# A change to a kernel

A Trainium2 kernel in raw Bass. Each change is traced through the code before it is run; then its result is given, and at the end why.

## The inputs

From the reference program:

~~~python
D_MODEL = 2048
BATCH = 1
SEQ = 256
DEPTH = 2
N_MIXERS = 2
PLE_DIM = 256
CONV_K = 31
FFN_CONV_K = 3
D_FF = 5632
DIFF_HEAD_DIM = 128
DIFF_HEADS = D_MODEL // (2 * DIFF_HEAD_DIM)
Q_BLOCK = 128
N_CONV_LAYERS = (DEPTH + 1) // 2
N_ATTN_LAYERS = DEPTH // 2
RMS_EPS = 1e-6
LN_EPS = 1e-5
MASK_VALUE = -1e30
kernel_name = "hybrid_conformer_conv_diff_attn_convffn"
_drawn_inputs = setup_inputs
def setup_inputs(seed: int = 0) -> dict:
    key = jax.random.key(seed)
    ks = jax.random.split(key, 32)
    D, F, dh = D_MODEL, D_FF, DIFF_HEAD_DIM
    na, nb = N_CONV_LAYERS, N_ATTN_LAYERS
    nrm = lambda k, shape, s: jax.random.normal(k, shape, jnp.float32) * s
    gain = lambda k, shape: 1.0 + 0.05 * jax.random.normal(k, shape, jnp.float32)
    return {
        "x": nrm(ks[0], (BATCH, SEQ, D), 1.0),
        "p": nrm(ks[1], (DEPTH, BATCH, SEQ, PLE_DIM), 1.0),
        "pre_mix_g": gain(ks[2], (DEPTH, D)),
        "post_mix_g": gain(ks[3], (DEPTH, D)),
        "conv_w_pw1": nrm(ks[4], (na, D, 2 * D), D ** -0.5),
        "conv_b_pw1": nrm(ks[5], (na, 2 * D), 0.02),
        "conv_w_dw": nrm(ks[6], (na, CONV_K, D), CONV_K ** -0.5),
        "conv_b_dw": nrm(ks[7], (na, D), 0.02),
        "conv_ln_g": gain(ks[8], (na, D)),
        "conv_ln_b": nrm(ks[9], (na, D), 0.02),
        "conv_w_pw2": nrm(ks[10], (na, D, D), D ** -0.5),
        "conv_b_pw2": nrm(ks[11], (na, D), 0.02),
        "attn_w_qkv": nrm(ks[12], (nb, D, 3 * D), D ** -0.5),
        "attn_lambda_q1": nrm(ks[13], (nb, dh), 0.1),
        "attn_lambda_k1": nrm(ks[14], (nb, dh), 0.1),
        "attn_lambda_q2": nrm(ks[15], (nb, dh), 0.1),
        "attn_lambda_k2": nrm(ks[16], (nb, dh), 0.1),
        "attn_subln_g": gain(ks[17], (nb, 2 * dh)),
        "attn_w_o": nrm(ks[18], (nb, D, D), D ** -0.5),
        "pre_ffn_g": gain(ks[19], (DEPTH, D)),
        "post_ffn_g": gain(ks[20], (DEPTH, D)),
        "ffn_w_in": nrm(ks[21], (DEPTH, D, 2 * F), D ** -0.5),
        "ffn_w_dw": nrm(ks[22], (DEPTH, FFN_CONV_K, 2 * F), FFN_CONV_K ** -0.5),
        "ffn_w_out": nrm(ks[23], (DEPTH, F, D), F ** -0.5),
        "ple_pre_g": gain(ks[24], (DEPTH, D)),
        "ple_w_gate": nrm(ks[25], (DEPTH, D, D), D ** -0.5),
        "ple_b_gate": nrm(ks[26], (DEPTH, D), 0.02),
        "ple_w_proj": nrm(ks[27], (DEPTH, PLE_DIM, D), PLE_DIM ** -0.5),
        "ple_post_g": gain(ks[28], (DEPTH, D)),
    }
def setup_inputs(seed=0):
    import zlib
    import numpy as np
    out = dict(_drawn_inputs(seed))
    spreads = {}
    factors = {'attn_lambda_q1': 64.0,
     'attn_lambda_k1': 54.752,
     'attn_subln_g': 2.691,
     'ple_pre_g': 4.48,
     'ple_b_gate': 24.143,
     'attn_lambda_q2': 6.281,
     'attn_lambda_k2': 6.853}
    for name, (base, spread) in spreads.items():
        noise = np.random.default_rng([zlib.crc32(name.encode()), seed]).standard_normal(out[name].shape)
        drawn = base * np.exp(spread * noise) if base else spread * noise
        out[name] = __import__('jax').numpy.asarray(drawn.astype(out[name].dtype))
    for name, factor in factors.items():
        out[name] = (out[name] * factor).astype(out[name].dtype)
    return out
~~~

## The kernel

This version passes the check below. Parts that the changes do not touch are left out, as marked.

~~~python
import math
from contextlib import ExitStack
import concourse.bass as bass
from concourse import mybir
F32 = mybir.dt.float32
F32R = mybir.dt.float32r
ALU = mybir.AluOpType
ACT = mybir.ActivationFunctionType
AX_X = mybir.AxisListType.X
P = 128
RING = 4
UNIT_KT = 2
UNIT_N = 512
PAIR_N = UNIT_N // 2
# ... lines 15 to 17 left out
class Tally:
    def __init__(self, sem):
        self.sem, self.n, self.loop = sem, 0, None
# ... lines 21 to 23 left out
    def value(self):
        return self.n if self.loop is None else self.loop[0] * self.loop[1] + self.n
# ... lines 26 to 33 left out
def trunk(nc, t, out):
    D = t["x"].shape[2]
    T = t["x"].shape[1]
    FF = t["ffn_w_out"].shape[1]
    DEPTH = t["p"].shape[0]
    PLE = t["p"].shape[3]
# ... lines 40 to 43 left out
    KT = D // P
    FT = FF // P
    HALVES = T // P
    NC = D // UNIT_N
    UPC = KT // UNIT_KT
    FUPC = FT // UNIT_KT
    PIECES = NC * HALVES
# ... lines 51 to 53 left out
    CH_GLU, CH_FFN, CH_QK = D // PAIR_N, FF // PAIR_N, D // PAIR_N
    ACT_PAIRS = 5
    PE_TAPS = 14
    WARM_UP, WARM = 6, 5
    GRING = 12
# ... lines 59 to 68 stand in the diff
        UNITS += units
    made_before, chunks = {}, 0
    for name in place:
# ... lines 72 to 78 stand in the diff
    HNORM = {"mix0": 0, "ffn0": 1, "ple0": 2, "mix1": 3, "ffn1": 4, "ple1": 5}
    BLOCKS, PV_LAG = HEADS * HALVES, 6
# ... lines 81 to 86 left out
    arena = -(-nc.sbuf_base // 32) * 32
    SLOT = 4096
    top = [arena + 4 * FT * 2 * T]
    nbytes = lambda shape: 4 * math.prod(shape[1:])
# ... lines 91 to 95 left out
    x_at = top[0]
# ... lines 97 to 101 left out
    ident = sb("ident", [P, P])
    ones = sb("ones", [P, P])
    p_rows = sb("p_rows", [P, HALVES, PLE])
    p_x = sb("p_x", [P, PLE // P, 2, T], F32R)
    stat = sb("stat", [P, HALVES, NC])
    hstat = sb("hstat", [P, HALVES, NC])
# ... lines 108 to 130 left out
    for layer in range(DEPTH):
# ... lines 132 to 142 left out
    def tenant(at, name, shape, dt=F32):
        assert at % 32 == 0
        return nc.alloc_sbuf_tensor_at(name, shape, dt, offset=at)
# ... lines 146 to 169 left out
    y_kept = tenant(x_at + nbytes([P, KT, T]), "y_kept", [P, PIECES, UNIT_N])
    x32 = tenant(x_at, "x32", [P, KT, T])
    xn = tenant(x_at + nbytes([P, KT, T]), "xn", [P, KT, T])
# ... lines 173 to 178 stand in the diff
    qk = tenant(arena, "qk", [P, HEADS, 4, T])
    v_sb = tenant(arena + 8 * SLOT, "v_sb", [P, HALVES, D])
    w_t = tenant(arena + 12 * SLOT, "w_t", [P, HEADS, 3, P])
    lam_rows = tenant(arena + 12 * SLOT, "lam_rows", [P, 4, P])
    score = tenant(arena + 15 * SLOT, "score", [P, 2, 2, T])
# ... lines 184 to 190 stand in the diff
            return ctx.enter_context(nc.semaphore(name))
        ps = ctx.enter_context(nc.psum_tensor("ps", [P, 8, UNIT_N], F32))
        tiles = ps[:].rearrange("p b (k t) -> p (b k) t", t=T)
# ... lines 194 to 197 left out
        units_used = sem("units_used")
        set_free = sem("set_free")
        consts_landed = {name: sem(f"consts_landed_{name}") for name in ("first", "second", "pool")}
        x_landed = [sem(f"x_landed{c}") for c in range(NC)]
        p_landed = sem("p_landed")
# ... lines 203 to 209 left out
        hstats_done = sem("hstats_done")
        var_ready = sem("var_ready")
        rstd_ready = sem("rstd_ready")
# ... lines 213 to 216 left out
        rstd_all_ready = sem("rstd_all_ready")
        p_turned = sem("p_turned")
        p_hi = sem("p_hi")
        p_ready = sem("p_ready")
        stats_done = sem("stats_done")
        h_updated = sem("h_updated")
# ... lines 223 to 228 stand in the diff
        x32_ready = sem("x32_ready")
        xn_ready = sem("xn_ready")
        glu_scaled = sem("glu_scaled")
        glu_done = sem("glu_done")
# ... lines 233 to 255 left out
        mid_hi = sem("mid_hi")
        mid_ready = sem("mid_ready")
# ... lines 258 to 263 stand in the diff
        sig_done = sem("sig_done")
# ... lines 265 to 276 left out
        lam_exps = sem("lam_exps")
# ... lines 278 to 284 stand in the diff
        def used(u):
            return u + RING
# ... lines 287 to 295 left out
        def wait_chunk(engine, name, c, half, units):
# ... lines 297 to 306 left out
        def glu_slot(u):
            return SLOT_OF[u % GRING]
# ... lines 309 to 324 left out
        def _(sp):
# ... lines 326 to 329 left out
            def token_stage(name, w, units, chunks_per_loop=1):
                wv = w.rearrange("(k p) n -> p k n", p=P)
                with sp.Fori(0, w.shape[1] // (UNIT_N * chunks_per_loop)) as i:
                    for n in range(chunks_per_loop * units):
                        cc, j = divmod(n, units)
                        u = place[name] + n
                        columns = bass.ds(i * (chunks_per_loop * UNIT_N) + cc * UNIT_N, UNIT_N)
                        load(i, chunks_per_loop * units, u,
                             [(raw[:, u % RING, q], wv[:, UNIT_KT * j + q, columns]) for q in range(UNIT_KT)])
            def feature_stage(name, w, blocks, chunks):
                wv = w.rearrange("(k p) (b n) -> p k b n", p=P, b=blocks)
# ... lines 341 to 347 left out
            def projection(layer, name, chunks):
                wv = t["ple_w_proj"][layer].rearrange("(k p) n -> p k n", p=P)
                for c in chunks:
# ... lines 351 to 356 stand in the diff
                if u >= GRING:
                    sp.wait_ge(glu_used, u - GRING + 1)
                for b in range(2):
                    sp.dma_start(wg[:, glu_slot(u), :, PAIR_N * b:PAIR_N * (b + 1)],
                                 wv[:, UNIT_KT * j:UNIT_KT * (j + 1), b, PAIR_N * c:PAIR_N * (c + 1)]).then_inc(glu_landed[glu_slot(u)], 16)
            rows = t["x"][0].rearrange("(h p) n -> p h n", p=P)
            def load_x(c):
                for n in range(2):
# ... lines 365 to 375 stand in the diff
                    sp.wait_ge(glu_used, max(n for n in range(CH_GLU * UPC) if glu_slot(n) == u) + 1)
                load(None, 0, u, [(raw[:, u % RING, q], wv[:, UNIT_KT * u + q, 0:UNIT_N]) for q in range(UNIT_KT)])
# ... lines 378 to 382 left out
            for layer in range(DEPTH):
# ... lines 384 to 391 left out
                wv = t["ple_w_gate"][layer].rearrange("(k p) n -> p k n", p=P)
# ... lines 393 to 397 left out
            for n in range(PIECES):
                c, half, columns = piece(n)
                sp.wait_ge(h_updated, PIECES * ADD["ple1"] + n + 1)
                sp.dma_start(rows[:, half, columns], h[:, half, columns]).then_inc(out_stored, 16)
            sp.wait_ge(out_stored, 16 * PIECES)
        @block.gpsimd
        def _(pool):
            nc.gpsimd.memset(ident[:], 0.0).then_inc(pool_consts, 1)
# ... lines 406 to 411 left out
            nc.gpsimd.memset(inv_d[:], 1.0 / D).then_inc(pool_consts, 1)
            load_constants(pool, "second")
            pool.wait_ge(x_landed[1], 32)
            load_constants(pool, "pool")
            rows_of_p = lambda layer: t["p"][layer, 0].rearrange("(h p) n -> p h n", p=P)
            powers = [0]
            def power(dst, src, n):
                powers[0] += 1
                pool.wait_ge(var_ready, powers[0])
                nc.gpsimd.tensor_tensor(dst, src, minus_half[:, 0:n], ALU.pow).then_inc(rstd_ready, 1)
# ... lines 422 to 424 left out
                pool.dma_start(bias[:], src.partition_broadcast(P)).then_inc(bias_landed, 16)
            pool.wait_ge(pool_consts, 6)
            power(rstd[:], meansq[:], HALVES)
            pool.wait_ge(glu_used, UPC)
            pool.dma_start(p_rows[:], rows_of_p(0)).then_inc(p_landed, 16)
            load_gain(t["post_mix_g"][0])
# ... lines 431 to 441 stand in the diff
                    pool.wait_ge(h_updated, PIECES * (ADD["ple0"] + 1))
# ... lines 443 to 452 left out
                if layer == 0:
                    pool.wait_ge(p_turned, 1)
                    pool.dma_start(p_rows[:], rows_of_p(1)).then_inc(p_landed, 16)
# ... lines 456 to 465 stand in the diff
                power(rstd[:], meansq[:], HALVES)
                power(rstd[:], meansq[:], HALVES)
        @block.scalar
        def _(act):
            act.sem_inc(stats_done, 1)
            act.sem_inc(hstats_done, 1)
            def split(i, per, first, n):
                for u in range(first, first + n):
                    act.wait_ge(landed[u % RING], plus(i, 32 * per // RING, 32 * (u // RING + 1)))
                    act.wait_ge(units_used, plus(i, per, slot_free(u)))
                    nc.scalar.copy(w_hi[:, u % RING], raw[:, u % RING]).then_inc(hi_split, 1)
# ... lines 477 to 483 left out
            def h_squares(norm, add=None, pieces=range(PIECES)):
                for n in pieces:
                    c, half, columns = piece(n)
                    if add is None:
                        act.wait_ge(x_landed[c], 32)
                    else:
                        act.wait_ge(h_updated, PIECES * ADD[add] + n + 1)
                    act.wait_ge(hstats_done, PIECES * HNORM[norm] + n + 1)
                    nc.scalar.activation(h_sink[:], h[:, half, columns], ACT.Square,
                                         accum_out=hstat[:, half, c:c + 1]).then_inc(hstats_done, 1)
            def x_high(left, scale, kts=range(KT)):
                for kt in kts:
                    if kt % 4 == 0:
                        act.wait_ge(turned, PIECES * (LEFT[left] - 1) + kt // 2 + 2)
                    nc.scalar.activation(x[:, kt, 0], tiles[:, turned_at(left, kt)], ACT.Copy, scale=scale(kt)).then_inc(x_hi, 1)
# ... lines 499 to 511 left out
            def new_h_behind(add, left, scale, first, project):
# ... lines 513 to 526 left out
            def keep_rstd(n, bank=6):
                act.wait_ge(spread, n)
                nc.scalar.copy(rstd_all[:], ps[:, bank, 0:T]).then_inc(rstd_all_ready, 1)
            def keep_columns(some):
                for g in some:
# ... lines 532 to 535 left out
                    nc.scalar.copy(dst[:, first:first + rows], ps[:, bank, at:at + rows]).then_inc(cols_ready, 1)
            keep_columns(range(1))
            h_squares("mix0", pieces=range(PIECES - HALVES))
            keep_columns(range(1, 2))
            h_squares("mix0", pieces=range(PIECES - HALVES, PIECES))
            keep_rstd(1, 4)
            keep_columns(range(2, len(groups)))
            act.wait_ge(cols_ready, len(groups))
            def gate_of(p):
                c, q = divmod(p, 2)
                if c:
# ... lines 547 to 578 left out
            for p in range(PAIRS):
                gate_of(p)
                first_taps(p)
                if p == 2:
                    square(0)
                    square(1)
# ... lines 585 to 590 stand in the diff
                if 3 <= p < PAIRS - 1:
                    square(p - 1)
                if p == PAIRS - 3:
                    act.wait_ge(glu_used, CH_GLU * UPC - 2 * UPC + 6)
# ... lines 595 to 597 left out
            act.wait_ge(glu_used, CH_GLU * UPC)
            split(None, 0, 1, RING - 1)
            for g in range(KT // 2):
                act.wait_ge(scaled, g + 1)
                for kt in range(2 * g, 2 * g + 2):
# ... lines 603 to 608 stand in the diff
            def token_stage(name, add, biases=False, done=0):
                def post(i, c):
                    end = place[name] + UPC * (c + 1 if i is None else 1 + peeled)
                    def made(half):
                        if biases:
                            act.wait_ge(biased, c * HALVES + (half + 1))
                        else:
                            wait_chunk(act, name, c, half, plus(i, UPC, used(end)))
                    y_squares(c * HALVES + PIECES * ADD[add], lambda half: ps[:, c * HALVES + half], c, made)
                peeled = int(done > 0)
                if done:
# ... lines 620 to 625 stand in the diff
                    def project_early(c):
                        act.wait_ge(units_used, used(place["early1"] + c + 1))
                        nc.scalar.copy(z_early[:, :, UNIT_N * c:UNIT_N * (c + 1)],
                                       ps[:, 4 + 2 * c:6 + 2 * c]).then_inc(early_ready, 1)
                    new_h_behind("ple0", "mix1", lambda kt: col("pre_mix_g", KT + kt), place["qk"], project_early)
                    def qk_chunk(i, c, s, last):
# ... lines 632 to 638 left out
                        act.wait_ge(units_used, plus(i, per, used(first + UPC)))
                        nc.scalar.copy(qk[:, c], ps[:, 4 * s:4 * s + 4, T:2 * T]).then_inc(low_copied, 1)
# ... lines 641 to 660 left out
                    def copy_weights(b):
                        act.wait_ge(wts_turned, b + 1)
                        blocks = slice(0, 1) if b % 2 == 0 else slice(1, 3)
# ... lines 664 to 697 left out
                    token_stage("wo", "mix1", done=2)
                new_h(f"mix{layer}", f"ffn{layer}", lambda kt: col("pre_ffn_g", layer * KT + kt), place[f"up{layer}"])
# ... lines 700 to 708 stand in the diff
                        split(i, per, first + UPC + RING + k, 1)
                    split(i, per, first + 2 * RING, RING)
                    act.wait_ge(units_used, plus(i, per, used(first + UPC)))
                    act.wait_ge(mid_ready, c + (layer * CH_FFN + 1))
                    nc.scalar.copy(ext[:, :, FK - 1:], ps[:, 4 * s:4 * s + 4, T:2 * T]).then_inc(low_copied, 1)
# ... lines 714 to 720 left out
                    act.wait_ge(taps_done, c + (layer * CH_FFN + 1))
# ... lines 722 to 729 left out
                def down_chunk(i, c, cc, last):
                    per, first = 2 * FUPC, place[f"down{layer}"] + FUPC * (c if i is None else cc)
                    split(i, per, first + 2 * RING, FUPC - RING - 1)
                    y_squares(c * HALVES + PIECES * ADD[f"ffn{layer}"], lambda half: ps[:, c * HALVES + half], c,
                              lambda half: wait_chunk(act, f"down{layer}", c, half, plus(i, per, used(first + FUPC))))
# ... lines 735 to 744 left out
                def squares(c):
                    y_squares(c * HALVES + PIECES * ADD[f"ple{layer}"],
                              lambda half: z[:, half, bass.ds(c * UNIT_N, UNIT_N)], c,
# ... lines 748 to 776 stand in the diff
                        squares(c)
                    chunk(i, UPC, place[f"gates{layer}"] + (0 if i is not None else UPC * (c - 1)), post, tail)
# ... lines 779 to 788 left out
        def _(dve):
# ... lines 790 to 793 left out
            stats = [0]
            def split(i, per, first, n):
                for u in range(first, first + n):
                    dve.wait_ge(hi_split, plus(i, per, u + 1))
                    dve.wait_ge(units_used, plus(i, per, slot_free(u)))
                    nc.vector.tensor_tensor(w_lo[:, u % RING], raw[:, u % RING], w_hi[:, u % RING].bitcast(F32),
                                            ALU.subtract).then_inc(split_done, 1)
# ... lines 801 to 807 left out
            def inverse_root(partial, count):
                stats[0] += 1
                step.mark(nc.vector.tensor_reduce(ssum[:], partial[:], AX_X, ALU.add))
                dve.wait_ge(dve_step, step.value())
                nc.vector.tensor_scalar(meansq[:], ssum[:], 1.0 / count, RMS_EPS, ALU.mult, ALU.add).then_inc(var_ready, 1)
            def x_low(left, scale, kts=range(KT)):
                for kt in kts:
                    if kt % 2 == 0:
                        dve.wait_ge(x_hi, KT * LEFT[left] + kt + 2)
                    nc.vector.scalar_tensor_tensor(x[:, kt, 1], tiles[:, turned_at(left, kt)], scale(kt), x[:, kt, 0].bitcast(F32),
                                                   ALU.mult, ALU.subtract).then_inc(x_ready, 1)
# ... lines 819 to 828 left out
            def residual(source, pieces):
                for n in pieces:
                    c, half, columns = piece(n)
                    nc.vector.scalar_tensor_tensor(h[:, half, columns], source(c, half), rstd[:, half:half + 1],
                                                   h[:, half, columns], ALU.mult, ALU.add).then_inc(h_updated, 1)
# ... lines 834 to 846 left out
            def new_h_behind(source, left, scale, first):
# ... lines 848 to 1021 left out
            low_of(5)
# ... lines 1023 to 1028 stand in the diff
                    dve.wait_ge(bias_landed, 16)
                def post(i, c):
                    bank = lambda half: ps[:, c * HALVES + half]
                    if biases:
                        end = place[name] + UPC * (1 + int(done > 0) if i is not None else c + 1)
                        add_bias(c, lambda half: wait_chunk(dve, name, c, half, plus(i, UPC, used(end))), bank, bank)
# ... lines 1035 to 1045 left out
            for layer in range(DEPTH):
                if layer == 1:
# ... lines 1048 to 1112 left out
                    def head_norm(c):
                        dve.wait_ge(rstd_ready, stats[0])
                        dve.wait_ge(o_copied, BPC * (c + 1))
                        for half in range(HALVES):
                            part = hn[:, half, UNIT_N * c:UNIT_N * (c + 1)].rearrange("p (a e) -> p a e", e=2 * DH)
# ... lines 1118 to 1124 stand in the diff
                        if 1 <= a <= BLOCKS:
                            weights(a - 1)
# ... lines 1127 to 1151 left out
                def p_low(layer):
                    dve.wait_ge(p_hi, layer + 1)
# ... lines 1154 to 1160 stand in the diff
                    def ahead(k):
                        split(i, per, first + UPC + RING + k, 1)
# ... lines 1163 to 1173 left out
                    dve.wait_ge(dve_step, step.value())
# ... lines 1175 to 1194 left out
                def down_chunk(i, c, cc, last):
                    per, first = 2 * FUPC, place[f"down{layer}"] + FUPC * (c if i is None else cc)
                    split(i, per, first + 2 * RING, FUPC - RING - 1)
                    dve.wait_ge(gain_landed, 16 * (ADD[f"ffn{layer}"] + 1))
# ... lines 1199 to 1207 left out
                left, first = f"ple{layer}", place[f"gate{layer}"]
# ... lines 1209 to 1233 stand in the diff
                            wait_chunk(dve, f"gate{layer}", 0, half, used(place[f"gate{layer}"] + UPC))
                        else:
                            end = place[f"gates{layer}"] + UPC * (c if i is None else 1)
                            wait_chunk(dve, f"gates{layer}", c - 1, half, plus(i, UPC, used(end)))
                    if i is not None or c:
                        dve.wait_ge(z_done, c * HALVES + PIECES * layer)
                    if i is None and not c:
                        dve.wait_ge(bias_landed, 16 * (layer + 2))
                        dve.wait_ge(gain_landed, 16 * (ADD[f"ple{layer}"] + 1))
# ... lines 1243 to 1250 stand in the diff
                        nc.vector.tensor_tensor(part, part, sig[:, half], ALU.mult).then_inc(z_done, 1)
                    times_gain(c * HALVES + PIECES * ADD[f"ple{layer}"], c,
# ... lines 1253 to 1268 left out
        def _(pe):
            pe.sem_inc(units_used, RING)
            mm = nc.tensor.matmul
# ... lines 1272 to 1278 left out
            def turn_h(add, chunks):
                left = {"ffn0": "ple0", "ffn1": "ple1"}.get(add)
                for c in chunks:
                    for n in range(4 * HALVES):
                        half, kt = (0, n) if n < 4 else (1, n - 4)
                        kt += 4 * c
                        if n == 0:
                            pe.wait_ge(h_updated, PIECES * ADD[add] + HALVES * c + 1)
                        if n == 2:
                            pe.wait_ge(h_updated, PIECES * ADD[add] + HALVES * (c + 1))
                        ins = nc.tensor.transpose(tiles[:, turned_at(left, kt), P * half:P * (half + 1)], h[:, half, P * kt:P * (kt + 1)], ident[:])
                    ins.then_inc(turned, HALVES)
# ... lines 1291 to 1327 left out
            def token_unit(u, bank, kts, operand, start, stop, between=lambda: None):
# ... lines 1329 to 1340 left out
            def token_chunk(i, first, bank, left=None, between=lambda j: None, start_with=4):
                for j in range(UPC):
                    u = first + j
                    if left is not None:
                        pe.wait_ge(x_ready, KT * LEFT[left] + max(2 * j + 2, start_with))
                    pe.wait_ge(split_done, plus(i, UPC, is_split(u)))
                    token_unit(u, bank, (2 * j, 2 * j + 1), x, j == 0, j == UPC - 1)
                    between(j)
            def token_stage(name, left, start_with=4):
                with pe.Fori(0, NC) as i:
                    token_chunk(i, place[name], lambda half: ps[:, i * HALVES + half], left, start_with=start_with)
# ... lines 1352 to 1357 left out
            def turn_x(c):
# ... lines 1359 to 1361 left out
                for kt in range(4 * c, 4 * c + 4):
                    for half in range(HALVES):
                        ins = nc.tensor.transpose(tiles[:, KT // 2 + kt % (KT // 2), P * half:P * (half + 1)],
                                                  h[:, half, P * kt:P * (kt + 1)], ident[:])
                    if kt % 2 == 1:
# ... lines 1367 to 1373 stand in the diff
                        ins = mm(ps[:, 4 * (c % 2) + f, 0:T], wg[:, glu_slot(u), q, P * f:P * (f + 1)], source[:, kt],
                                 start=kt == 0, stop=kt == KT - 1)
                return ins
            def keep_warm(n, bank):
                for _ in range(n):
                    mm(ps[:, bank, 0:P], ident[:], ident[:], start=True, stop=True)
# ... lines 1380 to 1384 left out
            for j in range(UPC):
                pe.wait_ge(x32_ready, UNIT_KT * (j + 1))
# ... lines 1387 to 1394 left out
            for j in range(UPC):
                glu_unit(0, j, (1, 3), x32).then_inc(glu_used, 1)
                if j == 0:
                    pe.wait_ge(pool_consts, 6)
                    spread_statistic(4, 1)
                if j == 1:
                    pe.wait_ge(consts_landed["pool"], 16 * (n_parts - len(groups[0][0]) - len(groups[1][0])))
                    turn_columns(range(2, len(groups)))
            pe.wait_ge(rstd_all_ready, 1)
            pe.wait_ge(cols_ready, len(groups))
            for c in range(1, CH_GLU):
                for q in range(2):
                    if c == 2:
                        pe.wait_ge(shift_ready, 1)
                    if c >= 2:
                        pe.wait_ge(glu_done, 2 * (c - 2) + q + 1)
                    for j in range(UPC):
# ... lines 1412 to 1417 stand in the diff
                            mm(ps[:, 0, 0:T], inv_p[:], vq[:, 0, 0], start=True, stop=True).then_inc(shift_made, 1)
                        if q == 1:
                            ins.then_inc(glu_used, 1)
# ... lines 1421 to 1445 left out
            for n in range(PE_TAPS):
                if n == PE_TAPS - 3:
                    stats_of(PAIRS - 2)
                ins = mm(ps[:, 6, 0:T], tap_diag[:, n], u_ext[:, PAIRS - 1, CK - PE_TAPS + n:CK - PE_TAPS + n + T],
# ... lines 1450 to 1459 stand in the diff
                        u = place["early1"] + c
                        pe.wait_ge(split_done, is_split(u))
                        pe.wait_ge(biased, 2 * PIECES - 2 * (EARLY[1] - 1 - c))
                        token_unit(u, lambda half: ps[:, 4 + 2 * c + half], (0, 1), p_x, True, True)
# ... lines 1464 to 1470 stand in the diff
                        if j == UPC - 1:
                            pe.wait_ge(rstd_all_ready, 3)
# ... lines 1473 to 1533 left out
                def turn_p(layer):
                    pe.wait_ge(p_landed, 16 * (layer + 1))
                    for k in range(PLE // P):
                        for half in range(HALVES):
                            ins = nc.tensor.transpose(tiles[:, 14 + k, P * half:P * (half + 1)],
                                                      p_rows[:, half, P * k:P * (k + 1)], ident[:])
                    ins.then_inc(p_turned, 1)
# ... lines 1541 to 1550 stand in the diff
                        pe.wait_ge(p_ready, layer + 1)
                        pe.wait_ge(rstd_all_ready, (2, 4)[layer])
                feature_stage(f"up{layer}", f"ffn{layer}", CH_FFN, embedding_rows)
                with pe.Fori(0, NC // 2) as i:
                    for cc in range(2):
                        for j in range(FUPC):
                            u = place[f"down{layer}"] + cc * FUPC + j
                            if cc == 0:
                                pe.wait_ge(mid_ready, CH_FFN * layer + j + 2)
                            pe.wait_ge(split_done, i * (2 * FUPC) + is_split(u))
                            token_unit(u, lambda half: ps[:, i * 4 + (2 * cc + half)], (2 * j, 2 * j + 1), mid, j == 0, j == FUPC - 1)
# ... lines 1562 to 1600 stand in the diff
        "conv_ln_b", "conv_w_pw2", "conv_b_pw2", "attn_w_qkv", "attn_lambda_q1", "attn_lambda_k1",
# ... lines 1602 to 1617 left out
~~~

## The check

Each version is built for the chip and then run in the instruction-level simulator with its race detector on. The run must end, and the outputs must be finite and agree with the reference within bounds. A version can fail by a data race, a semaphore race, a deadlock, NaN or inf, wrong values, a read of memory that it has not written, or a refusal by the build. The simulator fills memory that was never written with NaN and refuses most reads of bytes that still belong to an earlier tile. The race detector takes semaphore waits and drains, with what follows from them, as order. Queue order serves between TensorE's matmuls and transposes, except in the row-tile case below; on another engine it does not order a compute instruction's write after an earlier compute instruction's read, whatever the distance. It also counts as data races, when nothing orders them, two engines on one PSUM bank and 32-partition quadrant, reads included; two matmuls from different row tiles of one tiling mode into one bank and quadrant; and two Pool instructions in which different Q7 cores both read or both write the same 16 partitions, the cores being counted from each operand's start partition. A wait on an engine's compute instruction covers its earlier compute instructions. Most reads of SBUF or PSUM bytes last written under another tensor's name are refused, padding included.

## Change 1, to the kernel above

~~~diff
--- before.py
+++ after.py
@@ -59,10 +59,10 @@
     PAIRS = 2 * CH_GLU
     SUMMED = PAIRS - 2
     SLOT_OF = (6, 10, 7, 11, 0, 4, 8, 1, 2, 3, 5, 9)
-    EARLY = (0, 2)
+    EARLY = (2, 2)
     place, UNITS = {}, 0
     for name, units in (("pw2", NC * UPC),
-                        ("up0", CH_FFN * UPC), ("down0", NC * FUPC), ("proj0", NC), ("gate0", UPC), ("gates0", (NC - 1) * UPC),
+                        ("up0", CH_FFN * UPC), ("down0", NC * FUPC), ("proj0", NC - EARLY[0]), ("gate0", UPC), ("gates0", (NC - 1) * UPC),
                         ("early1", EARLY[1]), ("qk", CH_QK * UPC), ("v", NC * UPC), ("wo", NC * UPC),
                         ("up1", CH_FFN * UPC), ("down1", NC * FUPC), ("proj1", NC - EARLY[1]), ("gate1", UPC), ("gates1", (NC - 1) * UPC)):
         place[name] = UNITS
@@ -72,7 +72,7 @@
         stage = name.rstrip("01")
         if name == "pw2" or stage in ("down", "gate", "early", "proj", "gates", "v", "wo"):
             made_before[name] = chunks
-            chunks += {"gate": 1, "gates": NC - 1, "early1": EARLY[1], "proj1": NC - EARLY[1]}.get(name if name in ("early1", "proj1") else stage, NC)
+            chunks += {"gate": 1, "gates": NC - 1, "early1": EARLY[1], "proj": NC - EARLY[1]}.get(name if name == "early1" else stage, NC)
     sets_before = {"up0": 0, "qk": CH_FFN, "up1": CH_FFN + CH_QK}
     ADD = {"mix0": 0, "ffn0": 1, "ple0": 2, "mix1": 3, "ffn1": 4, "ple1": 5}
     LEFT = {"ln": 0, "ffn0": 1, "ple0": 2, "mix1": 3, "attn": 4, "ffn1": 5, "ple1": 6}
@@ -173,6 +173,8 @@
     tap_diag = tenant(x_at, "tap_diag", [P, PE_TAPS, P])
     wg = tenant(raw_at, "wg", [P, GRING, UNIT_KT, UNIT_N])
     z = tenant(arena, "z", [P, HALVES, D])
+    p_32 = tenant(arena + 5 * SLOT - nbytes([P, PLE // P, T]), "p_32", [P, PLE // P, T])
+    w_early = tenant(x_at + 4 * nbytes([P, 2, T]), "w_early", [P, EARLY[0], UNIT_KT, UNIT_N])
     z_early = tenant(arena + 16 * SLOT, "z_early", [P, HALVES, EARLY[1] * UNIT_N])
     sig = tenant(arena + 9 * SLOT, "sig", [P, HALVES, UNIT_N])
     bias = tenant(arena + 14 * SLOT, "bias", [P, D])
@@ -184,7 +186,8 @@
     probs = tenant(arena + 21 * SLOT, "probs", [P, 2, T])
     wts = tenant(arena + 21 * SLOT + SLOT // 2, "wts", [P, 2, T])
     assert top[0] <= nc.sbuf_usable_end, (top[0], nc.sbuf_usable_end)
-    z_saved = nc.dram_tensor("z_saved", [P, HALVES, EARLY[1] * UNIT_N], F32, kind="Internal").ap()
+    z_saved = [nc.dram_tensor(f"z_saved{layer}", [P, HALVES, EARLY[layer] * UNIT_N], F32, kind="Internal").ap()
+               for layer in range(DEPTH)]
     ctx = ExitStack()
     with ctx:
         def sem(name):
@@ -223,6 +226,7 @@
         low_copied = sem("low_copied")
         gates_ready = sem("gates_ready")
         glu_landed = [sem(f"glu_landed{s}") for s in range(GRING)]
+        half_landed = [sem(f"half_landed{u}") for u in range(UPC)]
         glu_used = sem("glu_used")
         first_half = sem("first_half")
         x_turned = sem("x_turned")
@@ -258,6 +262,9 @@
         biased = sem("biased")
         proj_ready = sem("proj_ready")
         y_moved = sem("y_moved")
+        early_loaded = sem("early_loaded")
+        p_copied = sem("p_copied")
+        early_made = sem("early_made")
         early_ready = sem("early_ready")
         early_stored = sem("early_stored")
         early_landed = sem("early_landed")
@@ -278,7 +285,7 @@
         dve_step = sem("dve_step")
         out_stored = sem("out_stored")
         def turned_at(left, kt):
-            homes = {"ple0": (12, 0, 12, 4), "ple1": (12, 8, 12, 4)}.get(left)
+            homes = {"ple0": (12, 8, 12, 4), "ple1": (12, 8, 12, 4)}.get(left)
             return kt if homes is None else homes[kt // 4] + kt % 4
         def projected(layer, c):
             return sum(NC - EARLY[n] for n in range(layer)) + c - EARLY[layer]
@@ -351,6 +358,11 @@
                     u = place[name] + c - chunks[0]
                     load(None, 0, u, [(raw[:, u % RING, q], wv[:, q, UNIT_N * c:UNIT_N * (c + 1)])
                                       for q in range(UNIT_KT)])
+            def load_first(u, f):
+                wv = t["conv_w_pw1"][0].rearrange("(k p) (b n) -> p k b n", p=P, b=2)
+                for q in range(UNIT_KT):
+                    sp.dma_start(wg[:, glu_slot(u), q].rearrange("p (b n) -> p b n", b=2)[:, :, P * f:P * (f + 1)],
+                                 wv[:, UNIT_KT * u + q, :, P * f:P * (f + 1)]).then_inc(glu_landed[glu_slot(u)] if f else half_landed[u], 16)
             def load_glu(u):
                 c, j = divmod(u, UPC)
                 wv = t["conv_w_pw1"][0].rearrange("(k p) (b n) -> p k b n", p=P, b=2)
@@ -365,11 +377,20 @@
                     columns = slice(UNIT_N * c + PAIR_N * n, UNIT_N * c + PAIR_N * (n + 1))
                     sp.dma_start(h[:, :, columns], rows[:, :, columns]).then_inc(x_landed[c], 16)
             load_constants(sp, "first")
-            for units, c in (((), 0), ((0,), 1), ((1, 2), 2), ((3, 4), 3), (range(5, CH_GLU * UPC), None)):
+            for units, c in (((), 0), ((0, 1), 1), ((2, 3), 2), ((4, 5), 3), ((6, 7), None)):
                 for u in units:
-                    load_glu(u)
+                    load_first(u, 0)
                 if c is not None:
                     load_x(c)
+            for u in range(UPC):
+                load_first(u, 1)
+            for u in range(UPC, CH_GLU * UPC):
+                load_glu(u)
+                if u == GRING + 2 * UPC:
+                    sp.wait_ge(glu_used, 2 * UPC)
+                    wv = t["ple_w_proj"][0].rearrange("(k p) n -> p k n", p=P)
+                    for c in range(EARLY[0]):
+                        sp.dma_start(w_early[:, c], wv[:, :, UNIT_N * c:UNIT_N * (c + 1)]).then_inc(early_loaded, 16)
             wv = t["conv_w_pw2"][0].rearrange("(k p) n -> p k n", p=P)
             for u in range(UPC):
                 if u < RING:
@@ -431,11 +452,13 @@
             pool.wait_ge(cols_turned, len(groups))
             load_bias(t["conv_b_pw2"][0])
             power(rstd[:], meansq[:], HALVES)
+            pool.wait_ge(early_ready, EARLY[0])
+            pool.dma_start(z_saved[0][:], z_early[:]).then_inc(early_stored, 16)
             power(rstd[:], meansq[:], HALVES)
             for layer in range(DEPTH):
                 if layer == 1:
-                    pool.wait_ge(early_ready, EARLY[1])
-                    pool.dma_start(z_saved[:], z_early[:]).then_inc(early_stored, 16)
+                    pool.wait_ge(early_ready, EARLY[0] + EARLY[1])
+                    pool.dma_start(z_saved[1][:], z_early[:]).then_inc(early_stored, 16)
                     power(rstd[:], meansq[:], HALVES)
                     for k, n in enumerate(("q1", "k1", "q2", "k2")):
                         pool.dma_start(lam_rows[:, k], t[f"attn_lambda_{n}"][0].partition_broadcast(P)).then_inc(lam_landed, 16)
@@ -456,10 +479,9 @@
                 pool.wait_ge(mid_ready, CH_FFN * (layer + 1) + 1)
                 load_gain(t["post_ffn_g"][layer])
                 power(rstd[:], meansq[:], HALVES)
-                if layer == 1:
-                    pool.wait_ge(early_stored, 16)
-                    pool.wait_ge(units_used, used(place["down1"] + NC * FUPC))
-                    pool.dma_start(z[:, :, 0:EARLY[1] * UNIT_N], z_saved[:]).then_inc(early_landed, 16)
+                pool.wait_ge(early_stored, 16 * (layer + 1))
+                pool.wait_ge(units_used, used(place[f"down{layer}"] + NC * FUPC))
+                pool.dma_start(z[:, :, 0:EARLY[layer] * UNIT_N], z_saved[layer][:]).then_inc(early_landed, 16)
                 pool.wait_ge(h_updated, PIECES * (ADD[f"ffn{layer}"] + 1))
                 load_gain(t["ple_post_g"][layer])
                 load_bias(t["ple_b_gate"][layer])
@@ -585,6 +607,11 @@
                     for n in range(PE_TAPS):
                         nc.scalar.activation(tap_diag[:, n], ident[:], ACT.Copy,
                                              scale=wconv[:, (CK - PE_TAPS + n) * KT + PAIRS - 1:(CK - PE_TAPS + n) * KT + PAIRS]).then_inc(diags_made, 1)
+                if p == 9:
+                    act.wait_ge(p_turned, 1)
+                    nc.scalar.copy(p_32[:], ps[:, 6:8, T:2 * T]).then_inc(p_copied, 1)
+                    act.wait_ge(p_copied, 1)
+                    nc.scalar.copy(p_x[:, :, 0], p_32[:]).then_inc(p_hi, 1)
                 if p == 1:
                     act.wait_ge(shift_made, 1)
                     nc.scalar.copy(nshift[:], ps[:, 0, 0:T]).then_inc(shift_ready, 1)
@@ -603,6 +630,8 @@
                     nc.scalar.activation(vq[:, kt, 0], vq[:, kt, 0], ACT.Silu, bias=col("conv_ln_b", kt),
                                          scale=col("conv_ln_g", kt)).then_inc(silu_ln, 1)
                 act.wait_ge(silu_ln, 2 * g + 2)
+                if g == 2:
+                    act.wait_ge(early_made, 1)
                 nc.scalar.copy(x[:, 2 * g:2 * g + 2, 0], vq[:, 2 * g:2 * g + 2, 0]).then_inc(x_hi, 2)
                 if g in (3, 5):
                     split(None, 0, RING + g // 2 - 1, 1)
@@ -620,6 +649,10 @@
                     chunk(None, 0, place[name], lambda: post(None, 0), done=done)
                 with act.Fori(0, NC - peeled) as i:
                     chunk(i, UPC, place[name] + UPC * peeled, lambda: post(i, i + 1 if peeled else i))
+            act.wait_ge(early_made, 1)
+            for c in range(EARLY[0]):
+                b = 5 - 2 * c
+                nc.scalar.copy(z_early[:, :, UNIT_N * c:UNIT_N * (c + 1)], ps[:, b:b + 2]).then_inc(early_ready, 1)
             token_stage("pw2", "mix0", biases=True, done=2)
             for layer in range(DEPTH):
                 if layer == 1:
@@ -700,9 +733,9 @@
                 def p_high(layer):
                     act.wait_ge(p_turned, layer + 1)
                     nc.scalar.copy(p_x[:, :, 0], tiles[:, 14:16]).then_inc(p_hi, 1)
+                keep_rstd((3, 5)[layer])
                 if layer == 0:
-                    p_high(0)
-                keep_rstd((3, 5)[layer])
+                    act.wait_ge(early_stored, 16)
                 def up_chunk(i, c, s):
                     per, first = 2 * UPC, place[f"up{layer}"] + UPC * s
                     def ahead(k):
@@ -748,29 +781,13 @@
                               lambda half: act.wait_ge(z_done, c * HALVES + (PIECES * layer + half + 1)))
                 def project(c):
                     act.wait_ge(units_used, used(place[f"proj{layer}"] + c - EARLY[layer] + 1))
-                    b = (2, 0)[layer] + 2 * (c % 2)
+                    b = 2 * (c % 2)
                     nc.scalar.copy(z[:, :, UNIT_N * c:UNIT_N * (c + 1)], ps[:, b:b + 2]).then_inc(proj_ready, 1)
                 gain_of = lambda kt: col("ple_pre_g", layer * KT + kt)
                 first = place[f"gate{layer}"]
+                new_h_behind(f"ffn{layer}", f"ple{layer}", gain_of, first, lambda c: project(EARLY[layer] + c))
                 if layer == 0:
-                    split(None, 0, first, 1)
-                    project(0)
-                    split(None, 0, first + 1, 1)
-                    x_high(f"ple{layer}", gain_of, range(0, 4))
-                    project(1)
-                    x_high(f"ple{layer}", gain_of, range(4, 8))
-                    h_squares(f"ple{layer}", f"ffn{layer}", range(0, 4))
-                    split(None, 0, first + 2, 1)
-                    project(2)
-                    split(None, 0, first + 3, 1)
-                    project(3)
-                    x_high(f"ple{layer}", gain_of, range(8, KT))
-                    split(None, 0, first + RING, 2)
-                    h_squares(f"ple{layer}", f"ffn{layer}", range(4, PIECES))
-                    split(None, 0, first + RING + 2, 2)
                     p_high(1)
-                else:
-                    new_h_behind("ffn1", "ple1", gain_of, first, lambda c: project(EARLY[1] + c))
                 def gate(i, c, tail=0):
                     def post():
                         sigmoid(c)
@@ -1023,6 +1040,8 @@
             low_of(6)
             split(None, 0, RING + 1, 1)
             low_of(7)
+            dve.wait_ge(p_hi, 1)
+            nc.vector.tensor_tensor(p_x[:, :, 1], p_32[:], p_x[:, :, 0].bitcast(F32), ALU.subtract).then_inc(p_ready, 1)
             def token_stage(name, add, biases=False, done=0):
                 dve.wait_ge(gain_landed, 16 * (ADD[add] + 1))
                 if biases:
@@ -1118,7 +1137,7 @@
                             nc.vector.tensor_tensor(part, part, orstd[:, 2 * c:2 * c + 2, half].unsqueeze(2).to_broadcast([P, 2, 2 * DH]),
                                                     ALU.mult).then_inc(hn_ready, 1)
                     head_gain = lambda kt: lam[:, 6 + kt % 2:7 + kt % 2]
-                    dve.wait_ge(early_stored, 16)
+                    dve.wait_ge(early_stored, 32)
                     for a in range(STEPS):
                         if a > PV_LAG:
                             copy_o(a - PV_LAG - 1)
@@ -1154,7 +1173,7 @@
                     nc.vector.tensor_tensor(p_x[:, :, 1], tiles[:, 14:16], p_x[:, :, 0].bitcast(F32),
                                             ALU.subtract).then_inc(p_ready, 1)
                 if layer == 0:
-                    p_low(0)
+                    dve.wait_ge(early_stored, 16)
                 def up_chunk(i, c, s):
                     per, first = 2 * UPC, place[f"up{layer}"] + UPC * s
                     number = c + (layer * CH_FFN + 1)
@@ -1209,25 +1228,9 @@
                 gain_of = lambda kt: col("ple_pre_g", layer * KT + kt)
                 kept = lambda c, half: y_kept[:, c * HALVES + half]
                 dve.wait_ge(y_moved, PIECES * (layer + 1))
+                new_h_behind(kept, left, gain_of, first)
                 if layer == 0:
-                    dve.wait_ge(dve_step, step.value())
-                    dve.wait_ge(rstd_ready, stats[0])
-                    residual(kept, range(PIECES // 2))
-                    split(None, 0, first - 1, 2)
-                    x_low(left, gain_of, range(0, 4))
-                    split(None, 0, first + 1, 1)
-                    x_low(left, gain_of, range(4, 8))
-                    residual(kept, range(PIECES // 2, PIECES))
-                    split(None, 0, first + 2, 2)
-                    x_low(left, gain_of, range(8, KT))
-                    split(None, 0, first + RING, 2)
-                    dve.wait_ge(hstats_done, PIECES * (HNORM[left] + 1) + 1)
-                    inverse_root(hstat, D)
-                    split(None, 0, first + RING + 2, 2)
-                    dve.wait_ge(rstd_ready, stats[0])
                     p_low(1)
-                else:
-                    new_h_behind(kept, left, gain_of, first)
                 def gate_post(i, c):
                     def made(half):
                         if i is None and not c:
@@ -1243,8 +1246,7 @@
                     add_bias(c, made, lambda half: ps[:, c * HALVES + half], lambda half: sig[:, half],
                              lambda half: rstd[:, half:half + 1])
                     dve.wait_ge(proj_ready, projected(layer, NC))
-                    if layer == 1:
-                        dve.wait_ge(early_landed, 16)
+                    dve.wait_ge(early_landed, 16 * (layer + 1))
                     for half in range(HALVES):
                         dve.wait_ge(sig_done, c * HALVES + (PIECES * layer + half + 1))
                         part = z[:, half, bass.ds(c * UNIT_N, UNIT_N)]
@@ -1367,7 +1369,10 @@
                         ins.then_inc(x_turned, 1)
             def glu_unit(c, j, blocks, source):
                 u = UPC * c + j
-                pe.wait_ge(glu_landed[glu_slot(u)], 32 * (u // GRING + 1))
+                if c == 0 and 0 in blocks:
+                    pe.wait_ge(half_landed[u], 32)
+                else:
+                    pe.wait_ge(glu_landed[glu_slot(u)], 32 * (u // GRING + 1))
                 for q in range(UNIT_KT):
                     kt = UNIT_KT * j + q
                     for f in blocks:
@@ -1412,6 +1417,13 @@
                         if c == 1 and q == 0:
                             pe.wait_ge(xn_ready, UNIT_KT * (j + 1))
                         ins = glu_unit(c, j, (q, 2 + q), xn)
+                        if c == 4 and q == 0 and j == 0:
+                            pe.wait_ge(p_landed, 16)
+                            for k in range(PLE // P):
+                                for half in range(HALVES):
+                                    turned_p = nc.tensor.transpose(ps[:, 6 + k, T + P * half:T + P * (half + 1)],
+                                                                   p_rows[:, half, P * k:P * (k + 1)], ident[:])
+                            turned_p.then_inc(p_turned, 1)
                         if c == 1 and q == 0 and j == 4:
                             pe.wait_ge(glu_done, 2)
                             pe.wait_ge(v_done, 1)
@@ -1450,10 +1462,22 @@
                          start=n == 0, stop=n == PE_TAPS - 1)
             ins.then_inc(pe_taps, 1)
             stats_of(PAIRS - 1).then_inc(moments, 1)
-            keep_warm(WARM, 5)
+            def project_early(c, half):
+                for k in range(PLE // P):
+                    ins = mm(ps[:, 5 - 2 * c + half], p_32[:, k, P * half:P * (half + 1)], w_early[:, c, k],
+                             start=k == 0, stop=k == PLE // P - 1)
+                return ins
+            pe.wait_ge(p_copied, 1)
+            pe.wait_ge(early_loaded, 16 * EARLY[0])
+            project_early(0, 0)
             spread_statistic(7, 2)
-            keep_warm(WARM, 5)
-            token_stage("pw2", "ln", 2)
+            project_early(0, 1)
+            project_early(1, 0)
+            project_early(1, 1).then_inc(early_made, 1)
+            token_chunk(None, place["pw2"], lambda half: ps[:, half], "ln", start_with=2)
+            pe.wait_ge(early_ready, EARLY[0])
+            with pe.Fori(0, NC - 1) as i:
+                token_chunk(i, place["pw2"] + UPC, lambda half: ps[:, (i + 1) * HALVES + half])
             for layer in range(DEPTH):
                 if layer == 1:
                     for c in range(EARLY[1]):
@@ -1464,7 +1488,7 @@
                     turn_h("ple0", range(NC // 2))
                     def between_qk(j):
                         if j == 2:
-                            pe.wait_ge(early_ready, EARLY[1])
+                            pe.wait_ge(early_ready, EARLY[0] + EARLY[1])
                             turn_h("ple0", range(NC // 2, NC))
                         if j == 6:
                             spread_statistic(6, 4)
@@ -1541,10 +1565,8 @@
                 def embedding_rows(j):
                     if j == 1:
                         turn_h(f"mix{layer}", range(NC // 2, NC))
-                    if j == 4 and layer == 0:
-                        turn_p(0)
-                    if j == 4 and layer == 1:
-                        keep_warm(2, 7)
+                    if j == 4:
+                        keep_warm(4, 7)
                     if j == 5:
                         spread_statistic(6, (3, 5)[layer])
                     if j == UPC - 1:
@@ -1562,39 +1584,22 @@
                 def project(c, between=lambda: None):
                     u = place[f"proj{layer}"] + c - EARLY[layer]
                     pe.wait_ge(split_done, is_split(u))
-                    if c < 2:
-                        pe.wait_ge(y_moved, PIECES * layer + 2 * c + 4)
-                    elif layer == 0:
-                        pe.wait_ge(proj_ready, c - 1)
-                    else:
-                        pe.wait_ge(y_moved, PIECES * layer + 2 * (c % 2) + 2)
-                    token_unit(u, lambda half: ps[:, (2, 0)[layer] + 2 * (c % 2) + half], (0, 1), p_x, True, True, between)
+                    pe.wait_ge(y_moved, PIECES * layer + 2 * (c % 2) + 2)
+                    token_unit(u, lambda half: ps[:, 2 * (c % 2) + half], (0, 1), p_x, True, True, between)
+                project(2)
+                project(3, lambda: turn_h(f"ffn{layer}", range(1)))
+                turn_h(f"ffn{layer}", range(1, NC // 2))
+                pe.wait_ge(proj_ready, projected(layer, 3))
+                keep_warm(WARM, 0)
+                def rest_of_h(j):
+                    if j == 2:
+                        pe.wait_ge(proj_ready, projected(layer, NC))
+                        turn_h(f"ffn{layer}", range(NC // 2, NC))
+                    if j == 5 and layer == 0:
+                        turn_p(1)
+                token_chunk(None, place[f"gate{layer}"], lambda half: ps[:, half], f"ple{layer}", rest_of_h)
                 if layer == 0:
-                    project(0)
-                    project(1)
-                    turn_h("ffn0", range(NC // 2))
-                    project(2)
-                    project(3)
-                    def rest_of_h(j):
-                        if j == 0:
-                            pe.wait_ge(proj_ready, projected(0, 3))
-                            turn_h("ffn0", range(NC // 2, NC))
-                        if j == 5:
-                            turn_p(1)
-                    token_chunk(None, place["gate0"], lambda half: ps[:, half], "ple0", rest_of_h, start_with=KT // 2)
-                    pe.wait_ge(proj_ready, projected(0, NC))
                     pe.wait_ge(p_ready, 2)
-                else:
-                    project(2)
-                    project(3, lambda: turn_h("ffn1", range(1)))
-                    turn_h("ffn1", range(1, NC // 2))
-                    pe.wait_ge(proj_ready, projected(1, 3))
-                    keep_warm(WARM, 0)
-                    def rest_of_h(j):
-                        if j == 2:
-                            pe.wait_ge(proj_ready, projected(1, NC))
-                            turn_h("ffn1", range(NC // 2, NC))
-                    token_chunk(None, place["gate1"], lambda half: ps[:, half], "ple1", rest_of_h)
                 with pe.Fori(0, NC - 1) as i:
                     token_chunk(i, place[f"gates{layer}"], lambda half: ps[:, (i + 1) * HALVES + half])
 _INS = ["x", "p", "pre_mix_g", "post_mix_g", "conv_w_pw1", "conv_b_pw1", "conv_w_dw", "conv_b_dw", "conv_ln_g",
~~~

### Trace

1. The hunks in order.
 - `EARLY` (2,2); `proj0` shrinks to 2 units; chunk counts use key "proj".
 - New tensors `p_32` and `w_early`; `z_saved` becomes a list.
 - New semaphores `half_landed`, `early_loaded`, `p_copied`, `early_made`; homes of "ple0" become (12, 8, 12, 4).
 - SP: `load_first` fills half units of `wg`; `w_early` is loaded after unit 28.
 - Pool: a store of `z_early` for layer 0, and a reload for both layers.
 - ACT: at p == 9 a copy from PSUM banks 6 and 7 into `p_32`, then `p_x`; an `early_made` wait at g == 2; copies into `z_early`; layer 0's tail uses `new_h_behind`.
 - DVE: the low part of `p_x` moves early; waits on `early_stored` and `early_landed` change.
 - PE: half waits; transposes of p inside the GLU loop at c == 4; `project_early` in banks 5, 6, 3, 4; pw2's first chunk is peeled; layer 0's tail is unified with layer 1's.

2. Unit counts. KT = 16, UPC = 8, NC = 4, FUPC = 22, CH_FFN = 22. The places are pw2 0, up0 32, down0 208, proj0 296, gate0 298, gates0 306, early1 330. `projected(0, 3)` = 3 - 2 = 1 and `projected(0, NC)` = 2; `projected(1, NC)` = 2 + 4 - 2 = 4. proj0 yields two `proj_ready` increments, so those targets are reachable. rstrip("01") turns "proj0" and "proj1" into "proj", giving 2 chunks each.

3. Half loads. Can a half count be short? `load_first(u, 0)` issues two DMAs of 16 on `half_landed[u]`, total 32; `load_first(u, 1)` gives `glu_landed` 32. In `wg`, b = 0 covers columns 0 to 255 and b = 1 the rest; f = 0 fills blocks 0 and 2, f = 1 blocks 1 and 3. `if c == 0 and 0 in blocks` waits for the first pair, otherwise `32 * (u // GRING + 1)`. Units 12 on wait for `glu_used` first. The counts agree.

4. `w_early`: x_at + 8192, length 2·2·512·4 = 8192 bytes, ending at x_at + 16384. `tap_diag` takes 14·512 = 7168 bytes from x_at, so they are disjoint. `x32` covers 16384 bytes from x_at, so its upper half is overwritten. Are its readers finished? The load follows `sp.wait_ge(glu_used, 2 * UPC)`; chunk 1 had waited `xn_ready` up to 16, so chunk 0 and the making of `xn` are over. The next writer is x, 2048 bytes per kt, so kt 4 to 7. `if g == 2: act.wait_ge(early_made, 1)` stands before kt 4 is written, and `early_made` sits on the last early matmul.

5. `p_32`: arena + 20480 - 2048 = 18432. The tenants of lines 146 to 169 are left out, so the overlap there cannot be tested, and the same holds for `z_early` at slot 16 during the conv stage. ACT writes `p_32` under that name and waits `p_copied` before reading it back; PE waits `p_copied`; DVE waits `p_hi` 1. Its printed readers are each ordered behind the write.

6. Now the transposes of p. The GLU matmul writes `ps[:, 4 * (c % 2) + f, 0:T]`. Chunk 3 has c % 2 = 1, so its four blocks are in banks 4 to 7: pair 6 in banks 4 and 6, pair 7 in banks 5 and 7. Chunk 4 uses banks 0 to 3. The new transposes, after chunk 4's first unit, write `ps[:, 6 + k, T + P * half:...]` for k = 0, 1: columns 256 to 511 of banks 6 and 7, all partitions. Are chunk 3's results out of those banks by then?

7. The waits before them: `pe.wait_ge(glu_done, 2 * (c - 2) + q + 1)` with c = 4, q = 0 is 5. Is one `glu_done` one pair? The same line at c = 2, q = 0 asks for 1 before overwriting banks 0 and 2 of pair 0, so yes. Five means pairs 0 to 4, ending in chunk 2. Pairs 6 and 7 have counts 7 and 8, which PE asks for only at c = 5. The other wait is `pe.wait_ge(p_landed, 16)`; Pool issues that DMA after `pool.wait_ge(glu_used, UPC)`, eight units, chunk 0 only. `glu_landed` concerns weights from SP, whose `glu_used` waits lead back to PE itself.

8. Does something else lead from pairs 6 and 7's reads to the transposes? `glu_unit` is printed whole and has only the weight wait; the loop body up to the transposes is printed too. No path is found. The exact readers in `gate_of` and its DVE partner are left out, but the reuse wait two chunks later shows that both banks of a pair are held for another engine until `glu_done`. So consumption of banks 6 and 7 by ACT or DVE is unordered with TensorE's write there. Different columns do not help: the Trainium skill's PSUM page says that a collision goes by bank and 32-partition quadrant, reads included, and the hardware does not arbitrate.

9. The reader, separately. At p == 9 ACT does `nc.scalar.copy(p_32[:], ps[:, 6:8, T:2 * T])` after `act.wait_ge(p_turned, 1)`. Pair 9 belongs to chunk 4. PE's next work, chunk 5, writes banks 4 and 6 at q = 0 after `glu_done` 7, and 5 and 7 at q = 1 after 8. Those counts come from pairs 6 and 7, before ACT's iteration p = 9. Does PE wait for `p_copied` here? Its only such wait stands after the conv taps. So chunk 5's matmuls can write banks 6 and 7 while ACT copies. Would the data survive? `start` clears written-bits, not data, and the output is 0:T, so the upper half keeps its values; the bank conflict is what remains. Lines 547 to 578 are left out and could delay ACT, but that would not close step 7.

10. Remaining PE places. `project_early` uses banks 5, 6, 3, 4; ACT copies `ps[:, 5:7]` and `ps[:, 3:5]`, matching. pw2 chunk 0 uses banks 0 and 1, and `pe.wait_ge(early_ready, EARLY[0])` precedes chunks in banks 2 to 7. `spread_statistic(7, 2)` keeps to bank 7.

11. `z_early` store and reload. ACT makes 2 increments of `early_ready`; Pool stores, `early_stored` 16; ACT and DVE wait 16 before the up stage overwrites slots 16 and 17. Layer 1 asks for 4 and 32. The reload waits `early_stored`, then the last down unit, before writing z; DVE waits `early_landed` 16 or 32. No cycle appears: PE's early matmuls need `p_copied`, `early_loaded` and `ln`'s statistic, none of which needs `early_made`.

12. Layer 0's tail. `project(2)` and `project(3)` use banks 0 to 3 after `y_moved` 2 and 4 of the layer; "ple0" turns go to banks 6 and 7, then 4 and 5, then 6 and 7, then 2 and 3 (two tiles per bank), the last half after `proj_ready` 2. That matches layer 1.

13. Weighing: the loads, counts and early projection hold on the printed lines. The transposes at c == 4 enter banks 6 and 7 with only pairs 0 to 4 known to be done, and ACT's copy at p == 9 is likewise open against chunk 5. The first is met first and holds whatever the timing, since no wait orders it. The forecast is a data race, on PSUM banks.

Verdict before the run: it fails with a data race (chance of passing: 10 in 100).

### Result

The version failed with a data race.

~~~text
PsumBankConflict: PSUM bank conflict (core 0): PE WRITE(ps) and the earlier Activation READ(ps) both use PSUM bank 6, partitions 0-31, and nothing orders them: the earlier instruction is Activation instruction #104 and engine PE is only synchronized with Activation instructions through #82.
Prior Instruction I-2801 : ACT Activation wait:S[glu_done]>=5 out=[dt.float32@glu_gate_90_set:[[512, 128], [1, 256]]] in=[dt.float32@ps_set+3072:[[4096, 128], [1, 256]], dt.float32@cols_72_set+54:[[706, 128], [1, 1]], 1, 0] func=ActivationFunctionType.Sigmoid  update:S[gates_ready]++1
Current Instruction I-9524 :  PE Matmult wait:S[p_landed]>=16 out=[dt.float32@ps_set+3328:[[4096, 128], [1, 128]]] in=[dt.float32@ident_54_set:[[128, 128], [1, 128]], dt.float32@p_rows_56_set:[[512, 128], [1, 128]]] start_tensor_calc=True stop_tensor_calc=True is_transpose=True tile_size=(128, 128) tile_position=(0, 0) 
~~~

## Trying a fix

Steps 6 to 8 found it: the transpose into bank 6 stands behind `glu_done` 5, while Activation #104, the Sigmoid of pair 6, still reads that bank. `glu_done` 8 must come first. Step 9's copy also needs `p_copied` before chunk 5, in the same patch.

~~~diff
--- before.py
+++ after.py
@@ -1414,9 +1414,12 @@
                     if c >= 2:
                         pe.wait_ge(glu_done, 2 * (c - 2) + q + 1)
+                    if c == 5 and q == 0:
+                        pe.wait_ge(p_copied, 1)
                     for j in range(UPC):
                         if c == 1 and q == 0:
                             pe.wait_ge(xn_ready, UNIT_KT * (j + 1))
                         ins = glu_unit(c, j, (q, 2 + q), xn)
-                        if c == 4 and q == 0 and j == 0:
+                        if c == 4 and q == 1 and j == UPC - 1:
+                            pe.wait_ge(glu_done, 2 * CH_GLU // 2)
                             pe.wait_ge(p_landed, 16)
                             for k in range(PLE // P):
~~~

CH_GLU is 8, so the new wait is for 8 and covers pairs 6 and 7. The transposes follow chunk 4's last matmul, before chunk 5 refills the banks, and `p_copied` holds chunk 5 behind ACT's read. A cycle is unlikely: ACT's copy at p == 9 needs only chunk 4. The risk is a second fault that this one hid, in the left-out tenants over `p_32`, `w_early` or `z_early`. Chance of passing: 62 in 100.

The patched version passed the check.

The run confirms the patch as a whole, in the simulator; it was not run on a chip. It cures the fault: 8 covers pairs 6 and 7, hence all of banks 4 to 7. `2 * CH_GLU // 2` gives 8 only because CH_GLU is 8; the count belongs to chunk 3's last pair. Chunk 5 is now held behind ACT's copy at p == 9. That wait was not tested alone, and the forecast's claim about that copy's needs rests partly on left-out lines.

## Why change 1 failed

The deciding rule is in the check and the Trainium skill's PSUM page: engines are kept apart by bank and quadrant, reads included, not by columns. Before the change only the GLU matmuls entered these banks in that loop's printed lines from chunk 4 on, each behind the `glu_done` count of the pair that it replaced, and p was turned later, in the up stage. An overlap in time on a chip raises a collision and can corrupt the reads; it was not run there.

The trace in hindsight. The forecast was right. Steps 6 to 8 decided it, and they hold.

Step 8 inferred the reader, since the body of `gate_of` is left out; the message settles it as ACT's Sigmoid on bank 6. Step 9's second fault, chunk 5's matmuls against the copy at p == 9, was never reported; on the printed waits it is likely real. The patched version closes it with the `p_copied` wait before chunk 5, in the same run as the first. Step 5's overlap question rests on left-out lines; the patch changes no address, and the passing run reported nothing there.

To carry over. When matmuls or transposes are slipped into a rotating PSUM schedule, check that the wait already passed covers the last read or write by another engine of that very bank in the same quadrants, not only of the bank the loop is about to reuse; free columns in the bank give no protection.
